# A change to a kernel

A Trainium2 kernel in raw Bass. Each change is traced through the code before it is run; then its result is given, and at the end why.

## The inputs

From the reference program:

~~~python
D_MODEL = 1024
BATCH = 1
SEQ = 256
DEPTH = 2
HEAD_DIM = 64
GLA_WIDTH = D_MODEL // 4
GLA_HEADS = GLA_WIDTH // HEAD_DIM
GLA_GATE_RANK = 16
GLA_GATE_TAU = 16.0
GLA_CHUNK = 16
SSD_WIDTH = D_MODEL // 2
SSD_HEADS = SSD_WIDTH // HEAD_DIM
SSD_GROUPS = 2
SSD_HEADS_PER_GROUP = SSD_HEADS // SSD_GROUPS
SSD_STATE = 64
SSD_CONV = 4
SSD_CHUNK = 64
SSD_XBC = SSD_WIDTH + 2 * SSD_GROUPS * SSD_STATE
RWKV_WIDTH = D_MODEL // 4
RWKV_HEADS = RWKV_WIDTH // HEAD_DIM
RWKV_DECAY_RANK = 64
RWKV_A_RANK = 64
RWKV_GATE_RANK = 128
RWKV_GN_EPS = 64e-5
MIX_WIDTH = GLA_WIDTH + SSD_WIDTH + RWKV_WIDTH
GLA_SPLITS = (GLA_WIDTH, GLA_WIDTH, GLA_WIDTH, GLA_WIDTH, GLA_GATE_RANK)
SSD_SPLITS = (SSD_WIDTH, SSD_XBC, SSD_HEADS)
RWKV_SPLITS = (RWKV_WIDTH, RWKV_WIDTH, RWKV_WIDTH, RWKV_DECAY_RANK, RWKV_A_RANK, RWKV_GATE_RANK)
GLA_COLS = sum(GLA_SPLITS)
SSD_COLS = sum(SSD_SPLITS)
RWKV_COLS = sum(RWKV_SPLITS)
N_IN = GLA_COLS + SSD_COLS + RWKV_COLS
N_EXPERTS = 16
TOP_K = 2
~~~

The reference program's inputs, by name, type and shape:

~~~text
x: float32 [1, 256, 1024]
w_in: float32 [2, 1024, 3352]
gla_w_alpha: float32 [2, 16, 256]
gla_b_alpha: float32 [2, 256]
gla_norm_g: float32 [2, 64]
ssd_conv_w: float32 [2, 4, 768]
ssd_conv_b: float32 [2, 768]
ssd_dt_bias: float32 [2, 8]
ssd_A_log: float32 [2, 8]
ssd_D: float32 [2, 8]
ssd_norm_g: float32 [2, 512]
rwkv_mu: float32 [2, 1024]
rwkv_w0: float32 [2, 256]
rwkv_w2: float32 [2, 64, 256]
rwkv_a0: float32 [2, 256]
rwkv_a2: float32 [2, 64, 256]
rwkv_g2: float32 [2, 128, 256]
rwkv_k_k: float32 [2, 256]
rwkv_k_a: float32 [2, 256]
rwkv_r_k: float32 [2, 4, 64]
rwkv_ln_g: float32 [2, 256]
rwkv_ln_b: float32 [2, 256]
w_out: float32 [2, 1024, 1024]
ln1_g: float32 [2, 1024]
ln1_b: float32 [2, 1024]
router_w: float32 [1024, 16]
router_b: float32 [16]
exp_w_gate: float32 [2, 16, 1024, 512]
exp_w_up: float32 [2, 16, 1024, 512]
exp_w_down: float32 [2, 16, 512, 1024]
ln2_g: float32 [2, 1024]
ln2_b: float32 [2, 1024]
~~~

## The kernel

This version passes the check below. Parts that the changes do not touch are left out, as marked.

~~~python
from contextlib import ExitStack
import concourse.bass as bass
import numpy as np
from concourse import mybir
ALU = mybir.AluOpType
ACT = mybir.ActivationFunctionType
AX = mybir.AxisListType
F32 = mybir.dt.float32
P = 128
HALF = 64
def hybrid_trunk(nc: bass.Bass, t: dict, out: bass.AP):
    L, D, N_IN = t["w_in"].shape
    S = t["x"].shape[1]
    TT = S // P
    KD = D // P
# ... lines 16 to 90 left out
    rows, n_rows = {}, 0
    for name, per in (("ssd_conv_w", TAPS * XB), ("ssd_conv_b", XB), ("rwkv_mu", 8), ("rwkv_w0", 2), ("rwkv_a0", 2),
                      ("rwkv_k_k", 2), ("rwkv_k_a", 2), ("rwkv_r_k", 2), ("gla_b_alpha", 2), ("ssd_norm_g", 4),
                      ("gla_norm_g", 1)):
        rows[name] = (n_rows, per)
        n_rows += L * per
    slot_of, before, landed = [], [], []
    seen, holds, at = [0] * (NSLOT + MORE + ONCE), [None] * (NSLOT + MORE + ONCE), 0
    for n, (l, name, h, parts) in enumerate(loads):
# ... lines 100 to 103 left out
        elif (name, h) == ("rw0", 0):
# ... lines 105 to 114 left out
    with ExitStack() as ctx:
        def sb(name, shape, dt=F32):
            return ctx.enter_context(nc.sbuf_tensor(name, shape, dt))
# ... lines 118 to 130 left out
        bank = [ctx.enter_context(nc.psum_tensor(f"bank{i}", [P, 512], F32)) for i in range(8)]
        ring = sb("ring", [P, NSLOT, 4, BCOL])
        x_tm = sb("x_rows", [P, TT, D])
        x_cm = sb("x_cm", [P, KD, S])
        ident = sb("ident", [P, P])
# ... lines 136 to 145 left out
        vec = sb("vec", [P, n_rows])
# ... lines 147 to 185 left out
        def mx(name, shape):
            return mixers.enter_context(nc.sbuf_tensor(name, shape, F32))
        heads = mx("heads", [P, TT, D])
        vec_rows = mx("vec_rows", [P, P])
# ... lines 190 to 204 left out
        rwc = big[:, 0:8 * S].rearrange("p (b s) -> p b s", b=8)
# ... lines 206 to 241 left out
        gu = x_cm[:, 0:2].rearrange("p k s -> p (k s)")
        act_g = x_cm[:, 2].rearrange("p (b s) -> p b s", b=FB)
        he = [x_cm[:, 3 + i].rearrange("p (b s) -> p b s", b=FB) for i in range(2)]
        slot_full = [ctx.enter_context(nc.semaphore(f"slot_full{i}")) for i in range(NSLOT + MORE)]
        rows_loaded = ctx.enter_context(nc.semaphore("rows_loaded"))
        slot_full += [rows_loaded] * ONCE
        x_moved = ctx.enter_context(nc.semaphore("x_moved"))
        small_loaded = ctx.enter_context(nc.semaphore("small_loaded"))
        out_ready = ctx.enter_context(nc.semaphore("out_ready"))
        ln_loaded = Signal("ln_loaded", 32)
        gn_loaded = Signal("gn_loaded", 32)
        masks_done = ctx.enter_context(nc.semaphore("masks_done"))
        s_small = ctx.enter_context(nc.semaphore("s_small"))
        rows_zero = ctx.enter_context(nc.semaphore("rows_zero"))
        pool_step = ctx.enter_context(nc.semaphore("pool_step"))
        vec_turned = ctx.enter_context(nc.semaphore("vec_turned"))
        vec_ready = ctx.enter_context(nc.semaphore("vec_ready"))
        SIG = {}
        STEPS = dict(t_gather=2, t_gcol=1 / GU, t_turn=1, t_scat=1, t_prow=1,
                     v_pick=1 / GU, v_gcol=2 / GU, v_gu=1, v_he=1, v_pick_t=1, v_ylo=1,
                     s_xg=2, s_silu=1, s_yhi=1)
        for name, per in dict(
                t_x=14, t_proj=14, t_lowrank=4, t_turned=5, t_pair=2, t_ltm=1, t_mv=2, t_lp=10, t_inv=10, t_xa=2,
                t_q=1, t_carry=1, t_srw=3, t_yrw=1, t_glaz=2, t_ssd_tm=3, t_edge=1, t_cb=1, t_seg=4, t_yssd=3,
                t_sssd=1, t_gkt=1, t_gsc=1, t_sgla=1, t_ygla=1, t_cat=4, t_mix=4, t_quarter=2, t_route=1, t_slots=1, t_first=KD, t_wgu=2 * NE, t_wd=2 * NE,
                t_pos=1, t_hid_more=NE * (ROUNDS - 1), t_y_more=NE * (ROUNDS - 1),
# ... lines 268 to 276 stand in the diff
            SIG[name] = Signal(name, per)
        for name, per in STEPS.items():
            SIG[name] = Signal(name, int(per * ROUNDS * NE))
        def done(name, l, n=None):
            assert n is None or 1 <= n <= SIG[name].per
            return SIG[name](l, n)
        def slot_ap(slot):
            if slot >= NSLOT + MORE:
                h = slot - NSLOT - MORE
                return once[:] if h == 2 else xg[:, 2 * h].rearrange("p u k s -> p (u k s)").rearrange("p (k n) -> p k n", k=4)
            return ring[:, slot] if slot < NSLOT else ring_more[:, slot - NSLOT]
        def inc(ins, name, by=1):
            SIG[name].given += by
            return ins.then_inc(SIG[name].sem, by)
        def last_use(l, name, h):
            kind = name.rstrip("0123456789")
            e = int(name[len(kind):] or 0)
            n = {"rw": 2 * e + 2, "xbc": 2 * e + 6, "qk": 10, "vg": 12, "z": 14, "out": e + 3,
                 "gate": 2 * e + h + 1, "up": 2 * e + h + 1, "down": 2 * e + h + 1}[kind]
            return {"out": "t_mix", "gate": "t_wgu", "up": "t_wgu", "down": "t_wd"}.get(kind, "t_proj"), l, n
        def vcol(name, l, b):
            at, per = rows[name]
            return vec[:, at + l * per + b:at + l * per + b + 1]
        def halves(h):
            return slice(HALF * (h % 2), HALF * (h % 2) + HALF), h // 2
        def tile_(j):
            return slice(P * j, P * j + P)
        def half(c):
            return slice(HALF * c, HALF * c + HALF)
        def chunk(j, c):
            return slice(P * j + CH * c, P * j + CH * c + CH)
        def col(i):
            return slice(CH * i, CH * i + CH)
        def by_row(h):
            return 2 * (h % 2) + h // 2
        def each(ap, n):
            return ap.unsqueeze(1).to_broadcast([P, n, ap.shape[-1]])
        def wide(ap, n):
            return ap.unsqueeze(2).to_broadcast([P, ap.shape[1], n])
        V, A, T, G = nc.vector, nc.scalar, nc.tensor, nc.gpsimd
        block = ctx.enter_context(nc.Block())
        x_banks = ((4, 5, 6, 7), (0, 1, 2, 3))
        x1_banks = ((0, 1), (2, 3, 4, 6))
        pair_bank = ((bank[6], bank[7]), (bank[4], bank[5]))
        proj_bank = (0, 1, 0, 1, 6, 0, 1, 7, 0, 1, 0, 1, 0, 5)
        srw_bank = (7, 2, 7)
        sgla_bank = (1, 2, 1)
        seg_bank = (0, 1, 7, 2)
        cat_bank = (7, 0, 1, 3)
        CROWD = HS + 0.5
        b_hid, b_turn, b_y = (bank[4], bank[5]), bank[6], bank[7]
        def two_ways(eng, l, emit):
            eng.wait_ge(*done("v_flag", l))
            flag = eng.value_load(crowded[0:1, 0:1], min_val=0, max_val=1)
            start = [(s, s.given) for s in SIG.values()]
            most = None
            for rounds, value in ((1, 0), (ROUNDS, 1)):
                for s, given in start:
                    s.given = given
                with eng.If(flag == value):
                    emit(rounds)
                most = [max(s.given, m) for (s, _), m in zip(start, most or [0] * len(start))]
            for (s, _), given in zip(start, most):
                s.given = given
        def units_in(g, rounds):
            return GU if rounds == 1 and g == 2 else GG
        def gather(g, k, out_, next_tile=None, units=GG):
            at, width = GG * (g % 2) * HS, units * HS
            for j in range(TT):
                if next_tile and j:
# ... lines 347 to 416 left out
        def first_half(pe, l):
# ... lines 418 to 420 left out
            for k in range(4):
                pe.wait_ge(*done("s_first", l, k + 1))
                for i, w in enumerate((wg, wu)):
                    T.matmul(b_hid[0][half_of(0, i), :], xg[:, 1, 0, k, :], w[:, k, :], start=(k == 0), stop=False)
                if k == 1:
                    for later in range(4, KD):
                        pe.wait_ge(*done("s_first", l, first_before(later)))
                        inc(gather(0, later, first_out(later)), "t_first")
        def keep_busy(b, n):
            for i in range(n):
                T.matmul(bank[b][:, 0:S], ident[:], level_mask[:, 0:4], start=True, stop=True)
        def experts_t(pe, l, rounds):
# ... lines 433 to 446 left out
            def hidden(n, h):
# ... lines 448 to 464 left out
                for k in range(4):
                    if n == 0 and h == 1 and rounds == 1:
                        pe.wait_ge(*done("s_first", l, 4 + k + 1))
# ... lines 468 to 472 left out
                elif h == 1:
                    inc(m, "t_hid_more")
            def turn(n):
# ... lines 476 to 478 left out
                for fb in range(FB):
                    m = T.transpose(b_turn[:, tile_(fb)], gu[:, fb::FB], ident[:])
                mark(m, "t_turn")
            def down(n, parts=(0, 1)):
                e, r = divmod(n, rounds)
                b = y_bank(n, N)
                if 0 in parts:
# ... lines 486 to 488 left out
                    elif n:
                        pe.wait_ge(*at("s_yhi", n))
                        pe.wait_ge(*at("v_ylo", n))
                for h in parts:
# ... lines 493 to 500 left out
                    elif h == 1:
# ... lines 502 to 514 left out
            def position_row(n):
# ... lines 516 to 519 left out
                for q in range(P // HS):
                    m = T.matmul(row_bank(n, N)[HS * q:HS * q + HS, 0:P], ident_b[0:NE, e:e + 1].to_broadcast([NE, HS]),
                                 pos_t[:, tile_(q % TT)], start=True, stop=True)
                mark(m, "t_prow")
            if rounds == 1:
                st.have(pe, "t_gather", KD)
                pe.wait_ge(*done("s_first", l, KD))
            else:
                pe.wait_ge(*at("v_pick", 1))
                pe.wait_ge(*done("s_first", l))
# ... lines 530 to 536 left out
            for j in range(TT):
                m = T.transpose(b_turn[0:NE, tile_(j)], pos[:, j, :], ident[:])
# ... lines 539 to 604 left out
        def experts_s(act, l, rounds):
# ... lines 606 to 615 left out
            def y_high(n):
# ... lines 617 to 619 left out
                mark(A.activation(y_hi[:], y_bank(n, N)[:], ACT.Copy), "s_yhi")
# ... lines 621 to 626 left out
            inc(A.activation(pos_t[:], b_turn[0:NE, 0:S], ACT.Copy), "s_pos")
# ... lines 628 to 643 left out
        def experts_v(dve, l, rounds):
            N, st = NE * rounds, Steps(l, rounds)
            at, mark = st.at, st.mark
            def picks(g):
# ... lines 648 to 650 left out
                elif rounds > 1:
# ... lines 652 to 731 left out
        def _(sp):
            for j in range(TT):
                sp.dma_start(x_tm[:, j, :], t["x"][0, tile_(j), :]).then_inc(x_moved, 16)
            def load_rows():
                sp.wait_ge(rows_zero, 2)
                for name, (at, per) in rows.items():
                    src = t[name]
                    if name == "gla_norm_g":
                        for h in range(2):
                            sp.dma_start(vec_rows[at:at + L, h * HD:(h + 1) * HD], src).then_inc(rows_loaded, 16)
# ... lines 742 to 744 left out
                    elif name == "rwkv_r_k":
# ... lines 746 to 748 left out
                    sp.dma_start(vec_rows[at:at + L * per, :], flat).then_inc(rows_loaded, 16)
            def load_small():
# ... lines 751 to 758 left out
                for dst, src in small:
                    sp.dma_start(dst, src).then_inc(small_loaded, 16)
# ... lines 761 to 766 left out
            for n, (l, name, h, parts) in enumerate(loads):
# ... lines 768 to 785 left out
                for src, c in parts:
                    dst = slot_ap(slot)
                    if c is None:
                        dst = dst.rearrange("p (b x) n -> p b (x n)", b=2)
                    else:
                        dst = dst[:, :, c:c + src.shape[2]]
                    sp.dma_start(dst, src).then_inc(slot_full[slot], 16)
            norm2_rows(L - 1)
            for n in range(2 * TT):
# ... lines 795 to 799 left out
                sp.dma_start(out[0, tile_(j), cs], x_tm[:, j, cs]).then_inc(x_moved, 16)
            sp.wait_ge(x_moved, 16 * 3 * TT)
        @block.gpsimd
        def _(pool):
# ... lines 804 to 812 left out
            G.memset(vec_rows[:], 0.0).then_inc(rows_zero, 1)
            step(G.memset(ident[:], 1.0))
            keep(ident[:], 0, [[-1, P]], 1)
            keep(ident[:], 0, [[1, P]], -1)
# ... lines 817 to 830 left out
            step(G.tensor_copy(ident_b[:], ident[:]))
            for q in range(P // LOWP):
                step(G.tensor_copy(dt_pick[LOWP * q:LOWP * q + LOWP, :],
                                   ident[LOWP * q:LOWP * q + LOWP, LOWP * q:LOWP * q + SH]))
# ... lines 835 to 839 left out
            for q in range(4):
                step(G.tensor_copy(quarters[2 * NE * q:2 * NE * q + 2 * NE, :],
                                   ident[2 * NE * q:2 * NE * q + 2 * NE, 2 * NE * q:2 * NE * q + 2 * NE]))
            step(G.memset(row_kind[:], 0.0))
            step(G.memset(row_head[:], 0.0))
            for q in range(4):
# ... lines 846 to 850 left out
                step(G.tensor_tensor(row_head[both, :], ident[both, 32 * q:32 * q + 4], ident[both, 32 * q + 4:32 * q + 8], ALU.add))
# ... lines 852 to 878 left out
            for l in range(L):
# ... lines 880 to 883 left out
                if l:
                    pool.wait_ge(rows_zero, 2 + l)
                    for dst, src in low_rank_loads(l):
                        pool.dma_start(dst, src).then_inc(gn_loaded.sem, 16)
# ... lines 888 to 892 left out
        def _(pe):
# ... lines 894 to 898 left out
            def residual(j, ks):
                for k in ks:
                    for hf in range(2):
                        T.matmul(bank[2 * j + hf][:].rearrange("p (c k) -> p k c", k=KD)[:, k], x_cm[:, k, tile_(j)],
# ... lines 903 to 907 left out
            def turn_tile(j, banks, name):
                for k in range(KD):
                    b, i = divmod(k, KD // len(banks))
                    m = T.transpose(bank[banks[b]][:, tile_(i)], x_tm[:, j, k::KD], ident[:])
                    if i == KD // len(banks) - 1:
                        inc(m, name)
            def turn_x(l):
                for j in range(TT):
                    if l and j == 0:
                        pe.wait_ge(*done("s_rstd", l - 1, 4))
                    elif l:
                        pe.wait_ge(*done("v_z", l - 1, TT + 1))
                    turn_tile(j, x_banks[j], "t_x")
            def project(l, i, between=None):
                if i in (0, 1, 4, 7):
                    pass
                elif i < 10:
                    pe.wait_ge(*done("v_proj", l, (1, 2, None, 3, 4, None, 6, 7)[i - 2]))
                else:
                    pe.wait_ge(*done(("s_qk", "s_qk", "s_vg", "v_gnvar")[i - 10], l, (1, 2, 1, 1)[i - 10]))
                dst = bank[proj_bank[i]]
                name = ("rw0", "rw0", "rw1", "rw1", "xbc0", "xbc0", "xbc1", "xbc1", "qk", "qk", "vg", "vg", "z", "z")[i]
                w = weights(l, name, first_columns=l == 0 and i == 0)
                def cm(out_, c, n):
                    for k in range(KD):
                        m = T.matmul(out_, w[:, k, c:c + n], x_cm[:, k, :], start=(k == 0), stop=(k == KD - 1))
                    return m
                def tm(out_, j, c, n):
                    for k in range(KD):
                        if k == KD // 2 and between:
                            between()
                        m = T.matmul(out_, x_cm[:, k, tile_(j)], w[:, k, c:c + n], start=(k == 0), stop=(k == KD - 1))
                    return m
                if i == 7:
                    c = XBC - BCOL
# ... lines 943 to 948 stand in the diff
                else:
                    m = tm(dst[:], i % 2, 0, BCOL)
                inc(m, "t_proj")
            for l in range(L):
                def proj(i, between=None):
                    project(l, i, between)
                if l == 0:
                    pe.wait_ge(pool_step, 3)
                    for i in range(10):
                        T.matmul(bank[0][:, 0:P], ident[:], ident[:], start=True, stop=True)
                    pe.wait_ge(x_moved, 16 * TT)
                    turn_x(0)
# ... lines 961 to 968 stand in the diff
                        pe.wait_ge(rows_loaded, 16 * (len(rows) + 1))
                        T.transpose(bank[4][:, 0:P], vec_rows[:], ident[:]).then_inc(vec_turned, 1)
                if l == 0:
                    pe.wait_ge(masks_done, 1)
                    pe.wait_ge(small_loaded, 16 * (13 + 3 * L))
                proj(4)
                pe.wait_ge(*done("v_gates", l, 1))
                if l:
                    pe.wait_ge(*gn_landed(l))
                for b in range(2):
                    m = T.matmul(bank[2][:, b * S:b * S + S], lr_w[0:HALF, b * P:b * P + P],
                                 fac[3][0:HALF, 0, :], start=True, stop=True)
                inc(m, "t_lowrank")
                for b in range(2):
                    m = T.matmul(bank[3][:, b * S:b * S + S], lr_w[HALF:P, b * P:b * P + P],
                                 rwc[HALF:P, 6, :], start=True, stop=True)
                inc(m, "t_lowrank")
                pe.wait_ge(*done("v_gates", l, 2))
                for j in range(TT):
                    m = T.matmul(bank[4][:, j * RW:j * RW + RW], fac[3][:, 1, tile_(j)], g2_w[:],
                                 start=True, stop=True)
                inc(m, "t_lowrank")
                pe.wait_ge(*done("s_sq", l))
                inc(T.matmul(bank[5][:], head_ones[:], fac[2], start=True, stop=True), "t_lowrank")
                for i in (5, 6, 7):
                    proj(i)
                def turned(dst, src):
                    for j in range(TT):
                        for b in range(2):
                            m = T.transpose(dst[:, j * RW + b * P:j * RW + b * P + P], src[:, b, tile_(j)], ident[:])
                    inc(m, "t_turned")
                pe.wait_ge(*done("v_proj", l, 5))
                turned(bank[6], rwc[:, 4:6])
# ... lines 1002 to 1004 left out
                pe.wait_ge(*done("s_g", l))
# ... lines 1006 to 1009 left out
                for j in range(TT):
                    m = T.matmul(bank[4][:, P + SH * j:P + SH * j + SH], low[:, tile_(j)], dt_pick[:], start=True, stop=True)
# ... lines 1012 to 1017 left out
                for j in range(TT):
                    for b in range(2):
                        m = T.matmul(bank[4][:, j * NH + 2 * b:j * NH + 2 * b + 2], fac[0][:, b, tile_(j)],
# ... lines 1021 to 1088 left out
                for j in range(TT):
                    pe.wait_ge(*done("v_inv", l, 9 + j))
                    for h in range(NH):
                        for c in range(2):
                            m = T.matmul(bank[2 + j][half(c), tile_(h)], inv_t[half(c), j, by_row(h), :],
# ... lines 1094 to 1096 left out
                for j in range(TT):
                    for b in range(2):
                        m = T.transpose(bank[6][:, j * GW + b * P:j * GW + b * P + P], gla_k[:, b, tile_(j)], ident[:])
# ... lines 1100 to 1120 left out
                pe.wait_ge(*done("v_gsc", l))
# ... lines 1122 to 1146 left out
                pe.wait_ge(*done("v_sgla", l))
# ... lines 1148 to 1159 left out
                def ssd_rows(j):
                    for b in range(4):
                        m = T.transpose(bank[j][:, tile_(b)], xbc[:, b, tile_(j)], ident[:])
# ... lines 1163 to 1176 left out
                inc(T.transpose(bank[6][:, 0:P], xbc[:, 4, tile_(0)], ident[:]), "t_ssd_tm")
# ... lines 1178 to 1184 left out
                for g in range(2):
                    ps = slice(HALF * g, HALF * g + HALF)
                    for j in range(TT):
                        m = T.matmul(bank[3][:, (j * 2 + g) * P:(j * 2 + g) * P + P], xbc[ps, 4, tile_(j)],
                                     xbc[ps, 5, tile_(j)], start=True, stop=True)
# ... lines 1190 to 1237 left out
                def heads_cm(i):
                    for b in (2 * i, 2 * i + 1):
                        for j in range(TT):
                            m = T.transpose(bank[cat_bank[i]][:, (b % 2) * S + P * j:(b % 2) * S + P * j + P],
                                            heads[:, j, b * P:b * P + P], ident[:])
                    inc(m, "t_cat")
                def mix(j, hf, part):
                    w = weights(l, f"out{hf}")
                    for b in part:
                        m = T.matmul(bank[4 + 2 * hf + j][:], x_cm[:, b, tile_(j)], w[:, b, :], start=(b == 0),
# ... lines 1248 to 1250 left out
                pe.wait_ge(*done("v_heads", l, 1))
# ... lines 1252 to 1254 left out
                for g in range(2):
                    ps = slice(HALF * g, HALF * g + HALF)
                    m = T.matmul(bank[2][:, 4 * HD * g:4 * HD * g + 4 * HD], xbc[ps, 5, tile_(1)], st_ssd[ps, :],
# ... lines 1258 to 1260 left out
                inc(m, "t_yssd")
                pe.wait_ge(*done("s_cat", l, 2))
                mix(0, 0, (0, 1))
                mix(0, 1, (0, 1))
                pe.wait_ge(*done("v_heads", l, 2))
                heads_cm(3)
                pe.wait_ge(*done("s_z", l))
                mix(1, 0, (0, 1))
                pe.wait_ge(*done("s_cat", l, 4))
                mix(0, 0, (6, 7))
                mix(0, 1, (6, 7))
                mix(1, 0, (6, 7))
                pe.wait_ge(*done("v_heads", l, 3))
                heads_cm(1)
                heads_cm(2)
                mix(1, 1, (0, 1, 6, 7))
                pe.wait_ge(*done("s_cat", l))
                for j in range(TT):
                    for hf in range(2):
                        mix(j, hf, range(2, 6))
                for j in range(TT):
                    if j:
                        keep_busy(4, 5)
# ... lines 1284 to 1290 stand in the diff
                        part = slice(2 * NE * (k % 4), 2 * NE * (k % 4) + 2 * NE)
                        m = T.matmul(bank[5 + 2 * j][part, 0:P], rout_pad[:, k, :], x_cm[:, k, tile_(j)],
                                     start=(k < 4), stop=(k >= 4))
                    inc(m, "t_quarter")
                    if j == 0:
                        residual(0, range(2))
                for j in range(TT):
                    pe.wait_ge(*done("v_quarter", l, j + 1))
                    m = T.matmul(bank[6][:, j * 2 * NE:j * 2 * NE + 2 * NE], logit_q[:, j, :], quarters[:], start=True, stop=True)
                inc(m, "t_route")
                residual(0, range(2, KD))
                residual(1, range(KD - 2))
                pe.wait_ge(*done("v_sel", l))
                chosen = sel_b[:].rearrange("p j e -> p (j e)")
                T.matmul(bank[5][:, 0:TT * NE], tri_b[:], chosen, start=True, stop=True)
                inc(T.matmul(bank[5][:, TT * NE:2 * TT * NE], ones_b[:], chosen, start=True, stop=True), "t_slots")
                residual(1, range(KD - 2, KD))
                pe.wait_ge(*done("v_first", l, 1))
                for k in range(4):
                    if k == 2:
                        pe.wait_ge(*done("v_flag", l))
                    elif k:
                        pe.wait_ge(*done("v_first", l, 2))
                    if first_before(k):
                        pe.wait_ge(*done("s_first", l, first_before(k)))
                    inc(gather(0, k, first_out(k), next_tile=None if k else lambda: pe.wait_ge(*done("v_first", l, 2))), "t_first")
                first_half(pe, l)
                two_ways(pe, l, lambda rounds: experts_t(pe, l, rounds))
                if l < L - 1:
                    turn_x(l + 1)
        E_HALF = float(np.exp(-0.5))
        def conv_taps(l, i):
            for b in range(2):
                blk = 2 * (i - 4) + b
                for tap in range(TAPS - 1):
                    s = TAPS - 1 - tap
                    yield (xbc[:, blk, s:], bank[proj_bank[i]][:, b * S:b * S + S - s], vcol("ssd_conv_w", l, tap * XB + blk))
        @block.vector
        def _(dve):
            c = Chain("v_chain")
            def do(ins):
                c.add(ins)
                c.join(dve)
            def recip1(ap, plus=True):
                do(V.tensor_scalar(ap, ap, 1.0, None, ALU.add))
                return V.reciprocal(ap, ap)
            def x_entry(l):
                if l == 0:
                    for j in range(TT):
                        for i in (0, 2):
# ... lines 1341 to 1354 stand in the diff
            V.memset(alpha_w[:], 0.0).then_inc(rows_zero, 1)
            x_entry(0)
            dve.wait_ge(pool_step, 3)
            do(V.tensor_scalar(ident_a[:], ident[:], ALPHA, None, ALU.mult))
            dve.wait_ge(vec_turned, 1)
            do(V.tensor_copy(vec[:], bank[4][:, 0:n_rows]))
            for dst, name, sc_, off in ((om_mu, "rwkv_mu", -1.0, 1.0), (om_ka, "rwkv_k_a", -1.0, 1.0),
                                        (neg_w0, "rwkv_w0", -1.0, 0.0), (neg_a0, "rwkv_a0", -1.0, 0.0)):
                at, per = rows[name]
                ins = V.tensor_scalar(dst[:], vec[:, at:at + L * per], sc_, off, ALU.mult, ALU.add)
                if dst is not neg_a0:
                    c.add(ins)
            c.join(dve)
            ins.then_inc(vec_ready, 1)
            dve.wait_ge(vec_ready, 1)
            def cat(p):
                return p.rearrange("p b s -> p (b s)")
            def anchors(cum, an):
                v = cum.rearrange("p b (c i) -> p b c i", i=CH)
                do(V.tensor_copy(an[:, :, 0, :], v[:, :, :, CH // 2 - 1]))
                do(V.tensor_tensor(an[:, :, 1, :], v[:, :, :, CH - 1], an[:, :, 0, :], ALU.subtract))
                c.add(V.tensor_tensor(an[:, :, 2, 0:NC - 1], an[:, :, 1, 0:NC - 1], an[:, :, 0, 1:NC], ALU.add))
                do(V.tensor_copy(an[:, :, 2, NC - 1:NC], an[:, :, 1, NC - 1:NC]))
            def minus_anchor(out_, cum, an):
                for b in range(2):
                    i = V.tensor_tensor(out_[:, b].rearrange("p (c i) -> p c i", i=CH),
                                        cum[:, b].rearrange("p (c i) -> p c i", i=CH),
                                        wide(an[:, b, 0, :], CH), ALU.subtract)
                    if b == 0:
                        c.add(i)
                return i
            def layer_norm(l, which):
                def sums(j, hf):
# ... lines 1388 to 1399 left out
                    if hf:
                        c.join(dve)
                        inc(V.bn_aggr(bn2[:, j, :], bn6[:, j].rearrange("p a b -> p (a b)")), "v_var")
                        if which and j == (0 if l < L - 1 else 1):
                            dve.wait_ge(*done("v_var", l, 2 * which + j + 1))
                            inc(V.tensor_scalar(neg_mean[:, 0:1], bn2[:, j, 0:1], -1.0, None, ALU.mult), "v_nmean")
                def standardize(j):
                    dve.wait_ge(*done("s_rstd", l, 2 * which + j + 1 + (which * j if l < L - 1 else 0)))
                    if which:
# ... lines 1409 to 1414 left out
                        inc(ins, "v_z")
                    else:
                        inc(V.tensor_scalar(x_tm[:, j], x_tm[:, j], bn2[:, j, 0:1], bn2[:, j, 1:2], ALU.subtract, ALU.mult), "v_z")
# ... lines 1418 to 1430 left out
                def quarter(j):
                    dve.wait_ge(*done("t_quarter", l, j + 1))
                    inc(V.tensor_copy(logit_q[:, j], bank[5 + 2 * j][:, 0:P]), "v_quarter")
                def x1_entry(j, banks):
                    n = KD // len(x1_banks[j])
                    for b in banks:
                        dve.wait_ge(*done("t_x", l, 8 + 2 * j + b + 1))
                        for i in range(n):
                            ins = affine_cm(x_cm[:, b * n + i, tile_(j)], bank[x1_banks[j][b]][:, tile_(i)], l, 0, b * n + i)
                        inc(ins, "v_x")
# ... lines 1441 to 1447 left out
                    x1_entry(1, (0, 1))
                    quarter(0)
                    quarter(1)
                    return
                sums(0, 0)
                sums(0, 1)
                sums(1, 0)
                if l < L - 1:
                    sums(1, 1)
                    standardize(1)
                    x_entry(l + 1)
                    affine_rows(0)
                    affine_rows(1)
                else:
                    sums(1, 1)
                    dve.wait_ge(*ln_loaded(l))
                    for n in range(2 * TT - 1):
                        out_half(n // 2, n % 2)
            for l in range(L):
                if l:
                    V.memset(alpha_w[:], 0.0).then_inc(rows_zero, 1)
                for i in range(4):
                    dve.wait_ge(*done("s_mu", l, i + 1))
                    for b in range(2):
                        k = 2 * i + b
                        ins = V.scalar_tensor_tensor(out=rwc[:, k, 1:], in0=bank[i % 2][:, b * S:b * S + S - 1],
                                                     scalar=vcol("rwkv_mu", l, k), in1=rwc[:, k, 1:],
                                                     op0=ALU.mult, op1=ALU.add)
                        if b == 0:
                            c.add(ins)
                    c.join(dve)
                    inc(ins, "v_proj")
                dve.wait_ge(*done("v_proj", l, 4))
                if l == 0:
                    dve.wait_ge(masks_done, 1)
                    dve.wait_ge(s_small, 1)
                    V.tensor_scalar(ssd_small[:, 1], ssd_small[:, 1], -1.0, None, ALU.mult).then_inc(vec_ready, 1)
                    dve.wait_ge(vec_ready, 2)
                dve.wait_ge(*done("s_low", l, 1))
                th = fac[3][0:HALF, 0, :]
                do(recip1(th))
                inc(V.tensor_scalar(th, th, 2.0, -1.0, ALU.mult, ALU.add), "v_gates")
                dve.wait_ge(*done("s_low", l, 2))
                inc(recip1(fac[3][:, 1, :]), "v_gates")
                def conv(i):
                    dve.wait_ge(*done("s_conv", l, i - 3))
                    for n, (o, p, w) in enumerate(conv_taps(l, i)):
                        if n % 3:
                            c.join(dve)
                        ins = V.scalar_tensor_tensor(out=o, in0=p, scalar=w, in1=o, op0=ALU.mult, op1=ALU.add)
                        if n < 5:
# ... lines 1499 to 1504 left out
                dve.wait_ge(*done("s_ez", l))
# ... lines 1506 to 1515 left out
                dve.wait_ge(*done("s_ea", l))
                do(recip1(cat(fac[1])))
                dve.wait_ge(*done("s_norm", l))
                for b in range(2):
                    c.add(V.scalar_tensor_tensor(out=fac[2][:, b], in0=rwc[:, 2 + b], scalar=vcol("rwkv_k_k", l, b),
# ... lines 1521 to 1533 left out
                do(V.tensor_tensor(rwc[:, 2:4], rwc[:, 2:4], fac[0], ALU.mult))
                for b in range(2):
                    ins = V.scalar_tensor_tensor(out=fac[0][:, b], in0=rwc[:, b], scalar=vcol("rwkv_r_k", l, b),
                                                 in1=rwc[:, 2 + b], op0=ALU.mult, op1=ALU.mult)
# ... lines 1538 to 1550 left out
                inc(V.tensor_tensor(k_cm[:], rwc[:, 2:4], b_cm[:], ALU.mult), "v_kcm")
# ... lines 1552 to 1554 left out
                inc(V.tensor_tensor(ar_cm[:, :, 1, :], rwc[:, 0:2], fac[3], ALU.mult), "v_rcm")
# ... lines 1556 to 1622 left out
                for r in range(2):
                    inc(V.tensor_tensor(gsc4(r), bank[(4, 7)[r]][:, 0:NH * CH].rearrange("p (h s) -> p h s", h=NH),
                                        each(chunk_mask[:, 1, :], NH), ALU.mult), "v_gsc")
                dve.wait_ge(*done("t_sgla", l))
                for i in range(NC - 1):
                    src = bank[sgla_bank[i]][:, i * P:i * P + P].rearrange("p (b n) -> p b n", b=2)
                    dst = st_gla[:, :, i + 1, :]
                    if i:
                        do(V.tensor_tensor(dst, src, st_gla[:, :, i, :], ALU.add))
                        src = dst
                    inc(V.tensor_tensor(dst, src, wide(anchor_g[:, :, 2, i], HD), ALU.mult), "v_sgla")
                    dve.wait_ge(*done("v_sgla", l, i + 1))
# ... lines 1635 to 1665 left out
                inc(V.tensor_reduce(dev, sq, AX.X, ALU.add), "v_gnvar")
                def group_norm_end():
# ... lines 1668 to 1683 left out
                    inc(ins, "v_heads")
# ... lines 1685 to 1702 left out
                inc(V.tensor_reduce(rr, yg2.rearrange("p (h n) -> p h n", n=HD), AX.X, ALU.add), "v_glasum")
# ... lines 1704 to 1717 left out
                inc(ins, "v_heads")
# ... lines 1719 to 1743 left out
                inc(ins, "v_heads")
                layer_norm(l, 0)
                dve.wait_ge(*done("s_route", l))
# ... lines 1747 to 1775 left out
                for j in range(TT):
                    do(V.scalar_tensor_tensor(out=pos[:, j], in0=bank[5][:, NE * j:NE * j + NE], scalar=1.0 + P * j,
                                              in1=rank[:, j], op0=ALU.add, op1=ALU.mult))
                    inc(pick_slots(0, 1, (j,)), "v_first")
# ... lines 1780 to 1792 left out
        def _(act):
            c = Chain("s_chain")
            def do(ins):
                c.add(ins)
                c.join(act)
            def flat(p):
                return p.rearrange("p b s -> p (b s)")
            A.preload_act_table_set("natural_log_exp_and_others")
            for j in range(TT):
                for i in (1, 3):
                    act.wait_ge(*done("t_x", 0, 4 * j + i + 1))
                    inc(A.activation(x_cm[:, 2 * i:2 * i + 2, tile_(j)],
                                     bank[x_banks[j][i]][:, 0:2 * P].rearrange("p (k s) -> p k s", k=2), ACT.Copy), "s_x")
            def affine_cm(dst, src, l, which, k):
                return A.activation(dst, src, ACT.Identity, scale=ln_cm[:, l, 2 * which, k:k + 1],
                                    bias=ln_cm[:, l, 2 * which + 1, k:k + 1])
            def x_entry(l, j, i):
                act.wait_ge(*done("t_x", l, 4 * j + i + 1))
                src = bank[x_banks[j][i]]
                for k in (2 * i, 2 * i + 1):
                    ins = affine_cm(x_cm[:, k, tile_(j)], src[:, tile_(k % 2)], l - 1, 1, k)
                inc(ins, "s_x")
            for l in range(L):
                if l == 0:
                    act.wait_ge(vec_ready, 1)
                for i in range(4):
                    act.wait_ge(*done("t_proj", l, i + 1))
                    for b in range(2):
                        k = 2 * i + b
                        ins = A.activation(rwc[:, k, :], bank[i % 2][:, b * S:b * S + S], ACT.Copy,
                                           scale=om_mu[:, l * 8 + k:l * 8 + k + 1])
                    inc(ins, "s_mu")
                if l == 0:
                    act.wait_ge(small_loaded, 16 * (13 + 3 * L))
                    A.activation(ssd_small[:, 1], ssd_small[:, 1], ACT.Exp).then_inc(s_small, 1)
                def conv(i):
                    act.wait_ge(*done("t_proj", l, i + 1))
                    for b in range(2):
                        blk = 2 * (i - 4) + b
                        ins = A.activation(xbc[:, blk, :], bank[proj_bank[i]][:, b * S:b * S + S], ACT.Identity,
                                           scale=vcol("ssd_conv_w", l, (TAPS - 1) * XB + blk), bias=vcol("ssd_conv_b", l, blk))
                    inc(ins, "s_conv")
                act.wait_ge(*done("v_proj", l, 4))
                inc(A.activation(fac[3][0:HALF, 0, :], rwc[0:HALF, 6, :], ACT.Exp, scale=-2.0), "s_low")
                inc(A.activation(fac[3][:, 1, :], rwc[:, 7, :], ACT.Exp, scale=-1.0), "s_low")
                for b in range(2):
                    ins = A.activation(fac[2][:, b], rwc[:, 2 + b], ACT.Square, scale=vcol("rwkv_k_k", l, b))
                inc(ins, "s_sq")
                conv(4)
                act.wait_ge(*done("t_lowrank", l, 1))
                for b in range(2):
                    ins = A.activation(fac[0][:, b], bank[2][:, b * S:b * S + S], ACT.Exp, scale=-1.0,
                                       bias=neg_w0[:, l * 2 + b:l * 2 + b + 1])
                inc(ins, "s_ez")
                act.wait_ge(*done("t_lowrank", l, 2))
# ... lines 1848 to 1850 left out
                inc(ins, "s_ea")
                act.wait_ge(*done("t_lowrank", l, 3))
                inc(A.activation(g_tm[:], bank[4][:].rearrange("p (j c) -> p j c", j=TT), ACT.Copy), "s_g")
# ... lines 1854 to 1857 left out
                inc(A.activation(flat(fac[2]), flat(fac[2]), ACT.Exp, scale=-0.5, bias=ln_shift[:]), "s_norm")
# ... lines 1859 to 1865 left out
                def turned(n, dst, src):
                    act.wait_ge(*done("t_turned", l, n))
                    inc(A.activation(dst, src[:].rearrange("p (j c) -> p j c", j=TT), ACT.Copy), "s_turned")
                def qk(i):
                    act.wait_ge(*done("t_proj", l, 9 + i))
                    inc(A.activation((gla_q, gla_k)[i][:], bank[i][:].rearrange("p (b s) -> p b s", b=2), ACT.Copy), "s_qk")
# ... lines 1872 to 1874 left out
                for j in range(TT):
                    ins = A.activation(a_w1[:, j, :, 0, :], bank[7][:, j * RW:j * RW + RW]
                                       .rearrange("p (h n) -> p h n", n=HD), ACT.Copy)
# ... lines 1878 to 1888 left out
                inc(A.activation(bonus[:].rearrange("p j h -> p (j h)"), bank[4][:, 0:TT * NH], ACT.Copy), "s_turned")
# ... lines 1890 to 1892 left out
                for j in range(TT):
                    inc(A.activation(a_w1[:, j, :, 1, :], bank[6][:, j * RW:j * RW + RW].rearrange("p (h n) -> p h n", n=HD),
                                     ACT.Copy), "s_mv")
                def lp(lev):
                    for j in range(TT):
                        act.wait_ge(*done("t_lp", l, lev * TT + j + 1))
                        inc(A.activation(lvls[lev % 2][:, j], bank[2 + j][:, 0:NH * CH].rearrange("p (h s) -> p h s", h=NH), ACT.Copy), "s_lp")
                def vg(i):
                    act.wait_ge(*done("t_proj", l, 11 + i))
                    A.activation(gla_vg[:, i, 0:GW], bank[i % 2][:, 0:GW], ACT.Copy)
# ... lines 1903 to 1919 left out
                for j in range(TT):
                    act.wait_ge(*done("t_xa", l, j + 1))
                    inc(A.activation(a_w1[:, j].rearrange("p h a n -> p (h a n)"), bank[2 + j][:], ACT.Copy), "s_xa")
                act.wait_ge(*done("t_gkt", l))
                inc(A.activation(gla_kt[:], bank[6][:].rearrange("p (j c) -> p j c", j=TT), ACT.Copy), "s_gln")
# ... lines 1925 to 1929 left out
                for j in range(TT):
                    act.wait_ge(*done("t_ssd_tm", l, j + 1))
                    inc(A.activation(heads[:, j, GW:GW + SW], bank[j][:], ACT.Copy), "s_xs")
                act.wait_ge(*done("t_edge", l))
                inc(A.activation(b_tm[:], bank[6][:, 0:P], ACT.Copy), "s_xs")
# ... lines 1935 to 1939 left out
                for two in range(2):
# ... lines 1941 to 1946 left out
                    if two == 0:
                        act.wait_ge(*done("v_gnvar", l))
                        rstd(gn[:, 1], gn[:, 1], HD, eps_gn, "s_gnr")
                    else:
                        act.wait_ge(*done("v_glasum", l))
# ... lines 1952 to 1954 left out
                def cat_cm(n, i):
                    act.wait_ge(*done("t_cat", l, n))
                    for b in range(2):
                        inc(A.activation(x_cm[:, 2 * i + b, :], bank[cat_bank[i]][:, b * S:b * S + S], ACT.Copy,
# ... lines 1959 to 1970 left out
                def ln_rstd(which, j):
                    act.wait_ge(*done("v_var", l, 2 * which + j + 1))
                    rstd(bn2[:, j, 1:2], bn2[:, j, 1:2], 1, eps_ln, "s_rstd")
                def x1_cm(j, b):
                    act.wait_ge(*done("t_x", l, 8 + 2 * j + b + 1))
                    n = KD // len(x1_banks[j])
                    for i in range(n):
                        ins = affine_cm(x_cm[:, b * n + i, tile_(j)], bank[x1_banks[j][b]][:, tile_(i)], l, 0, b * n + i)
                    inc(ins, "s_x")
# ... lines 1980 to 1986 left out
                inc(A.activation(rt[:, 1], bank[6][:, 0:2 * TT * NE].rearrange("p (j e) -> p j e", j=TT)[:, :, 0:NE], ACT.Exp,
                                 scale=-1.0), "s_route")
                act.wait_ge(*done("s_route", l, 1))
                inc(A.activation(rt[:, 1], rt[:, 1], ACT.Copy, bias=1.0), "s_route")
                for k in range(KD):
                    act.wait_ge(*done("t_first", l, k + 1))
                    inc(affine_x1(xg[:, 1, :, k, :], first_out(k), l, k), "s_first")
                chained = c.n
                def experts_and_norm(rounds):
# ... lines 1996 to 1998 left out
                    if l < L - 1:
                        ln_rstd(1, 0)
                        act.wait_ge(*done("v_nmean", l))
                        act.wait_ge(*done("s_rstd", l, 3))
                        do(A.activation(neg_mean[:, 1:2], neg_mean[:, 0:1], ACT.Copy, scale=bn2[:, 0, 1:2]))
# ... lines 2004 to 2013 left out
                    else:
                        for j in range(TT):
                            ln_rstd(1, j)
                        act.wait_ge(*done("v_nmean", l))
                        act.wait_ge(*done("s_rstd", l, 4))
                        do(A.activation(neg_mean[:, 1:2], neg_mean[:, 0:1], ACT.Copy, scale=bn2[:, 1, 1:2]))
# ... lines 2020 to 2022 left out
        for name, signal in SIG.items():
            last = {"v_z": 1, "v_x2": TT}.get(name, 0)
# ... lines 2025 to 2045 left out
~~~

## The check

Each version is built for the chip and then run in the instruction-level simulator with its race detector on. The run must end, and the outputs must be finite and agree with the reference within bounds. A version can fail by a data race, a semaphore race, a deadlock, NaN or inf, wrong values, a read of memory that it has not written, or a refusal by the build. The simulator fills memory that was never written with NaN and refuses most reads of bytes that still belong to an earlier tile.

## Change 1, to the kernel above

~~~diff
--- before.py
+++ after.py
@@ -268,9 +268,9 @@
                 v_proj=8, v_gates=2, v_ssmax=1, v_decay=1, v_ratio=1, v_bonus=1, v_kcm=1, v_bcm=1, v_rcm=1,
                 v_pair=4, v_inv0=2, v_lvl=10, v_inv=10, v_q=1, v_carry=1, v_srw=3, v_gz=1, v_gcum=1, v_gqk=1,
                 v_dt=2, v_da=1, v_lhs=2, v_w=4, v_xdt=2, v_xw=1, v_sssd=1, v_yssd=2,
-                v_gsc=2, v_sgla=3, v_gnvar=1, v_glasum=1, v_heads=3, v_var=4, v_nmean=1, v_z=3, v_x=4, v_quarter=2, v_first=2,
+                v_gsc=2, v_sgla=3, v_gnvar=1, v_glasum=1, v_heads=3, v_var=4, v_nmean=1, v_z=3, v_x=6, v_quarter=2, v_first=2,
                 v_sel=1, v_flag=1, v_x2=2,
-                s_x=10, s_route=2, s_first=KD, s_mu=4, s_conv=3, s_low=2, s_sq=1, s_ez=1, s_ea=1, s_g=1, s_norm=1,
+                s_x=8, s_route=2, s_first=KD, s_mu=4, s_conv=3, s_low=2, s_sq=1, s_ez=1, s_ea=1, s_g=1, s_norm=1,
                 s_e=3, s_turned=5,
                 s_mv=2, s_lp=10, s_xa=2, s_qk=2, s_vg=2, s_z=2, s_gln=1, s_ge=1, s_silx=3, s_dtl=1, s_seg=4,
                 s_edge=2, s_xs=3, s_rssd=2, s_gnr=1, s_rgla=1, s_cat=8, s_rstd=5, s_expl=1, s_pos=1).items():
@@ -943,6 +943,14 @@
                     for k in range(KD):
                         q = slice(LOWP * (k % 4), LOWP * (k % 4) + LOWP)
                         m = T.matmul(dst[q, 0:S], w[:, k, c:c + LOWP], x_cm[:, k, :], start=(k < 4), stop=(k >= 4))
+                elif i == 0:
+                    for j in range(TT):
+                        pe.wait_ge(*done("s_x", l, 2 * j + 2))
+                        pe.wait_ge(*done("v_x", l, 2 * j + 2))
+                        for b in range(2):
+                            for k in range(KD):
+                                m = T.matmul(dst[:, b * S + P * j:b * S + P * j + P], w[:, k, b * P:b * P + P], x_cm[:, k, tile_(j)],
+                                             start=(k == 0), stop=(k == KD - 1))
                 elif i < 10:
                     for b in range(2):
                         m = cm(dst[:, b * S:b * S + S], (2 * (i % 2) + b) * P if i != 6 else b * P, P)
@@ -961,8 +969,6 @@
                     pe.wait_ge(*done("v_x", 0, 1))
                     for i in range(3):
                         T.matmul(bank[4][:, 0:S], ident[:], x_tm[:, 0, 0:S], start=True, stop=True)
-                pe.wait_ge(*done("s_x", l, 6))
-                pe.wait_ge(*done("v_x", l, 2))
                 for i in range(4):
                     proj(i)
                     if l == 0 and i == 0:
@@ -1284,7 +1290,7 @@
                     pe.wait_ge(*done("v_z", l, j + 1))
                     turn_tile(j, x1_banks[j], "t_x")
                 for j in range(TT):
-                    pe.wait_ge(*done("s_x", l, 6 + 2 * j + 2))
+                    pe.wait_ge(*done("s_x", l, 4 + 2 * j + 2))
                     if j:
                         pe.wait_ge(*done("v_x", l))
                     for k in range(KD):
@@ -1341,14 +1347,14 @@
                             dve.wait_ge(*done("t_x", l, 4 * j + i + 1))
                             ins = V.tensor_copy(x_cm[:, 2 * i:2 * i + 2, tile_(j)],
                                                 bank[x_banks[j][i]][:, 0:2 * P].rearrange("p (k s) -> p k s", k=2))
-                            inc(ins, "s_x" if j else "v_x")
+                            inc(ins, "v_x")
                     return
                 for j in range(TT):
                     for i in (1, 3):
                         dve.wait_ge(*done("t_x", l, 4 * j + i + 1))
                         for k in (2 * i, 2 * i + 1):
                             ins = affine_cm(x_cm[:, k, tile_(j)], bank[x_banks[j][i]][:, tile_(k % 2)], l - 1, 1, k)
-                        inc(ins, "v_x" if j else "s_x")
+                        inc(ins, "v_x")
             def affine_cm(dst, src, l, which, k):
                 return V.tensor_scalar(dst, src, ln_cm[:, l, 2 * which, k:k + 1], ln_cm[:, l, 2 * which + 1, k:k + 1],
                                        ALU.mult, ALU.add)
~~~

### Trace

1. The diff, hunk by hunk.
 - Hunk 1: `v_x` goes from 4 to 6 per layer and `s_x` from 10 to 8.
 - Hunk 2: `project` gains a branch for `i == 0`. It waits per token tile j on `s_x` and `v_x`, then writes `dst[:, b * S + P * j : ... + P]`, where dst is `bank[proj_bank[0]]`, bank 0.
 - Hunk 3: the waits on `s_x` 6 and `v_x` 2 ahead of `proj(0..3)` go.
 - Hunk 4: the wait before the router's quarter matmuls becomes `4 + 2 * j + 2`.
 - Hunks 5 and 6: VectorE's `x_entry` always increments `v_x`, for layer 0 and for later layers.

2. Counts of hunks 1, 5 and 6. At l = 0, VectorE runs j = 0, 1 with i = 0, 2, which is four increments of `v_x`. ScalarE runs j = 0, 1 with i = 1, 3, which is four of `s_x`. Later in the layer VectorE's `x1_entry(1, (0, 1))` gives `v_x` two more, making 6. The old total of `s_x` was 4 + 2 + 4 = 10, so ScalarE's x1 part is 4, and 4 + 4 = 8 agrees. For l ≥ 1 VectorE again gives four. ScalarE's calls of `x_entry(l, j, i)` stand in lines that are left out, but the old constant 10 requires four of them as well. The constants are consistent.

3. Hunk 4. After entry `s_x` stands at 4. For j = 0 the wait is 6, which is two x1 increments for tile 0 (`x1_banks[0]` has two banks). For j = 1 it is 8, together with `v_x` at its full 6. Previously the values were 8 and 10 with an entry of 6. The shift is exact, and this one closes.

4. Values of the new waits, l = 0. At j = 0: `s_x` ≥ 2 and `v_x` ≥ 2. ScalarE's first two increments are (j 0, i 1) and (j 0, i 3). VectorE's first two are (j 0, i 0) and (j 0, i 2). So all eight blocks `x_cm[:, 0:8, 0:128]` are written when the j = 0 matmuls begin. At j = 1: `s_x` ≥ 4 and `v_x` ≥ 4 cover `x_cm[:, :, 128:256]`. Each semaphore now has one incrementing engine during entry, so the partial value 2 has only one meaning. The reads of `x_cm` are covered.

5. Accumulation groups in bank 0. The column ranges are, for j = 0, 0:128 (b = 0) and 256:384 (b = 1); for j = 1, 128:256 and 384:512. Each group runs k = 0..7 to its end before the next begins. Does the next `start` harm a finished group? The Trainium skill's PSUM page says that `first_mm` clears the bits of the bank and not the data, and a finished group needs no more accumulation. The operand shapes are lhsT [128, 128] and rhs [128, 128] into [128, 128], all legal. The last m is (j 1, b 1, k 7), and `inc(m, "t_proj")` follows it once. MATMULs complete in program order, so one increment covers all 32. The columns `b * P` with b = 0, 1 equal the old `(2 * (0 % 2) + b) * P`. The arithmetic is equivalent.

6. Who else holds bank 0 at that moment? `x_banks = ((4, 5, 6, 7), (0, 1, 2, 3))`. `turn_x(0)` runs both j before any projection. For j = 1, `turn_tile` uses banks[0] = 0 for k = 0, 1. It writes `bank[0][:, 0:256]`, and increments `t_x` to 5. The reader at l = 0 is VectorE, in trip (j 1, i 0): `dve.wait_ge(*done("t_x", 0, 5))`, then `V.tensor_copy(x_cm[:, 0:2, 128:256], bank[0][:, 0:2 * P]...)`, then `v_x` becomes 3.

7. Does anything on TensorE wait for that third `v_x` before the j = 0 matmuls write bank 0? The queue between the transposes and the matmuls, with the printed lines:
 - `pe.wait_ge(*done("v_x", 0, 1))`, value 1.
 - Three matmuls into `bank[4][:, 0:S]`. Bank 4 was read by (j 0, i 0), which `v_x` 1 covers.
 - `weights(...)`, whose body is left out. It serves the arrival of weights, and a DMA of weights does not depend on VectorE's read of bank 0.
 - The new waits, `s_x` ≥ 2 and `v_x` ≥ 2.
 Value 2 is reached when VectorE has finished (j 0, i 2) from bank 6. The read of bank 0 is the next VectorE instruction and carries value 3. ScalarE's `s_x` says nothing about it: at value 2 it has only read banks 5 and 7.

8. Was this covered before? The removed waits were `s_x` ≥ 6 and `v_x` ≥ 2. In the old code VectorE's j = 1 copies incremented `s_x`, and 6 was the full entry count, so all of banks 0 to 3 had been read. The removed lines did two jobs: they guarded the reads of `x_cm`, and they guarded the reuse of bank 0 after its transposes. The new branch keeps the first job and for j = 0 drops the second.

9. The overlap in bytes. The first new matmul, b = 0, k = 0, start, writes `bank[0][:, 0:128]` on 128 partitions. The pending copy reads columns 0:256 of the same bank, so columns 0:128 are the same bytes. The b = 1 group writes 256:384, another range but the same bank and quadrants. By the same PSUM page, TensorE writing while VectorE reads one bank in one quadrant raises `PSUM_COLLISION`. The read and the write have no semaphore between them in this direction.

10. Later layers. `turn_x(l)` again puts tile 1, i = 0 in bank 0. VectorE takes i = 1, 3 there, so the reader of bank 0 must be ScalarE's part, in left-out lines. If its order is j first, that read is its third `s_x`, again beyond the value 2. This depends on unseen lines and is not needed.

11. Remaining places. `proj(1)` writes bank 1 only after the j = 1 waits on the same queue, with 4 and 4, when all of banks 0 to 3 have been read. Those values also order banks 2 and 3 for the low-rank products. No wait here asks for more than its engine supplies: the copies need only `t_x`, already issued earlier on TensorE, so no cycle forms.

12. Weighing. Counts, operands, accumulation and `x_cm` reads hold. One fault is in layer 0: the j = 0 matmuls overwrite bank 0 with only `v_x` ≥ 2, while VectorE's copy of tile 1, blocks 0 and 1, ends at `v_x` 3. The absence of ordering holds on every schedule and is met at the first projection, before any wrong value could reach an output. The forecast is a data race on PSUM bank 0.

Verdict before the run: it fails with a data race (chance of passing: 4 in 100).

### Result

The version failed with a data race.

~~~text
PsumBankConflict: PSUM bank conflict (core 0): PE WRITE(bank0) and the earlier DVE READ(bank0) both use PSUM bank 0, partitions 0-31, and nothing orders them: the earlier instruction is DVE instruction #4 and engine PE is only synchronized with DVE instructions through #3.
Prior Instruction I-13708 : DVE TensorCopy wait:S[t_x]>=5 out=[dt.float32@x_cm_set+128:[[2048, 128], [256, 2], [1, 128]]] in=[dt.float32@bank0_set:[[512, 128], [1, 256]]]  update:S[v_x]++1
Current Instruction I-840 :  PE Matmult wait:S[v_x]>=2 out=[dt.float32@bank0_set:[[512, 128], [1, 128]]] in=[dt.float32@x_cm_set:[[2048, 128], [1, 128]], dt.float32@ring_set:[[16384, 128], [1, 128]]] start_tensor_calc=True stop_tensor_calc=False tile_size=(128, 128) tile_position=(0, 0) 
~~~

## Trying a fix

Steps 6 to 8 found this. The message pairs I-840, PE's write of bank 0 after `v_x` 2, with I-13708, the DVE copy after `t_x` 5 whose own increment makes `v_x` 3. Step 10's counterpart in later layers is likely ScalarE's third `s_x`, so both waits need 3 for tile 0.

~~~diff
--- before.py
+++ after.py
@@ -946,6 +946,6 @@
                 elif i == 0:
                     for j in range(TT):
-                        pe.wait_ge(*done("s_x", l, 2 * j + 2))
-                        pe.wait_ge(*done("v_x", l, 2 * j + 2))
+                        pe.wait_ge(*done("s_x", l, 3 + j))
+                        pe.wait_ge(*done("v_x", l, 3 + j))
                         for b in range(2):
                             for k in range(KD):
~~~

With `3 + j`, tile 0 waits for 3 and tile 1 still for 4. In layer 0, `v_x` 3 includes the copy out of bank 0. The totals stay 6 and 8, and entry gives four of each signal, so no wait lacks a supplier. The chief risk is layer 1: ScalarE's entry calls are left out, and `s_x` 3 covers bank 0 only if they run tile by tile with i = 0 first. That order is likely. Chance of passing: 87 in 100.

The patched version passed the check.

The pass bears out `3 + j` in the simulator; the patched version was not run on a chip. It cures the fault with more order than needed, and tile 0 gives up overlap with each engine's third entry step. "both waits need 3" is false in layer 0, where `s_x` 2 suffices. Raising `s_x` guesses at left-out calls. "only if" is false too: bank 0 may be any of ScalarE's first three reads.

## Why change 1 failed

The deciding rule, from the message and the PSUM page, is that accesses by two engines to one bank and quadrant need an order. In the passing kernel `done("s_x", l, 6)` protected these lines: VectorE's tile 1 copies counted into `s_x`, and 6 was its whole entry count. A chip run can be harmed: that page gives `PSUM_COLLISION` and wrong reads on overlap, and an early write also destroys the transposed input. Chip: not run.

The trace in hindsight. Step 7 decided it. Steps 6, 8 and 9 supply the earlier transpose, the lost wait and the overlapping bytes, and they hold.

One false detail, in step 1 and repeated at the head of step 2: "Hunks 5 and 6" for `x_entry`. Both edits stand in one hunk, the fifth; the diff has five.

Steps 2 and 10 touch ScalarE's later-layer entry calls, which are left out, and both said so; the verdict did not need them. The failing run stopped at a layer 0 pair. The patched version's pass supports the new `v_x` and `s_x` counts in the simulator, but it does not settle step 10, since no run reached the later layer with `s_x` ≥ 2.

To carry over. When a full wait before a matmul is split into per-tile partial waits, check that the waits ahead of each part together cover the last read of the destination PSUM bank as well as the operand's writes.
